# A change to a kernel

A Trainium2 kernel in Tile. Each change is traced through the code before it is run; then its result is given, and at the end why.

## The inputs

From the reference program:

~~~python
D_MODEL = 1024
BATCH = 1
SEQ = 2048
DEPTH = 1
N_HEADS = 16
HEAD_DIM = D_MODEL // N_HEADS
N_MIXERS = 2
CHUNK = 64
LEFT_CHUNKS = 8
BAND = (LEFT_CHUNKS + 1) * CHUNK
REL_CLIP = 128
N_REL = (CHUNK - 1) + REL_CLIP + 1
Q_BLOCK = 128
D_FF = int(math.ceil(D_MODEL * 8 / 3 / 256) * 256)
N_A_LAYERS = (DEPTH + N_MIXERS - 1) // N_MIXERS
RMS_EPS = 1e-6
kernel_name = "hybrid_chunkattn_stickbreak_trunk"
_drawn_inputs = setup_inputs
def setup_inputs(seed: int = 0) -> dict:
    key = jax.random.key(seed)
    ks = jax.random.split(key, 12)
    d, f = D_MODEL, D_FF
    nrm = lambda k, shape, fan: jax.random.normal(k, shape, jnp.float32) * (fan ** -0.5)
    gain = lambda k: 1.0 + 0.02 * jax.random.normal(k, (DEPTH, d), jnp.float32)
    return {
        "x": jax.random.normal(ks[0], (BATCH, SEQ, d), jnp.float32),
        "g_pre_mix": gain(ks[1]),
        "g_post_mix": gain(ks[2]),
        "w_qkv": nrm(ks[3], (DEPTH, d, 3 * d), d),
        "w_o": nrm(ks[4], (DEPTH, d, d), d),
        "rel_bias": 0.5 * jax.random.normal(ks[5], (N_A_LAYERS, N_HEADS, N_REL), jnp.float32),
        "g_pre_ffn": gain(ks[6]),
        "g_post_ffn": gain(ks[7]),
        "w_gate": nrm(ks[8], (DEPTH, d, f), d),
        "w_up": nrm(ks[9], (DEPTH, d, f), d),
        "w_down": nrm(ks[10], (DEPTH, f, d), f),
    }
def setup_inputs(seed=0):
    import zlib
    import numpy as np
    out = dict(_drawn_inputs(seed))
    spreads = {}
    factors = {'g_post_mix': 3.414, 'g_pre_ffn': 3.305, 'g_post_ffn': 4.957}
    for name, (base, spread) in spreads.items():
        noise = np.random.default_rng([zlib.crc32(name.encode()), seed]).standard_normal(out[name].shape)
        drawn = base * np.exp(spread * noise) if base else spread * noise
        out[name] = __import__('jax').numpy.asarray(drawn.astype(out[name].dtype))
    for name, factor in factors.items():
        out[name] = (out[name] * factor).astype(out[name].dtype)
    return out
~~~

## The kernel

This version passes the check below.

~~~python
from contextlib import ExitStack
import concourse.bass as bass
import concourse.tile as tile
from concourse import mybir
from concourse._compat import with_exitstack
from concourse.masks import make_identity
F32 = mybir.dt.float32
F32R = mybir.dt.float32r
AF = mybir.ActivationFunctionType
ALU = mybir.AluOpType
PSUM = bass.MemoryType.PSUM
DRAM = bass.MemoryType.DRAM
P = 128
D = 1024
SEQ = 2048
NH = 16
NPAIR = NH // 2
DFF = 2816
KT = D // P
HALF = 512
GROUP = 2 * HALF
NG = SEQ // GROUP
NF = DFF // P
LEFT = 4
N_REL = 192
EXT = 768
EPS = 1e-6
BIG = 1.0e38
C512 = 0.216
C256 = 0.110
QK_COST = 2 * KT * 3 * C512
V_COST = 4 * KT * 3 * C256
@with_exitstack
def trunk(
    ctx: ExitStack,
    tc: tile.TileContext,
    x: bass.AP,
    gains: bass.AP,
    w_a: bass.AP,
    w_o: bass.AP,
    rel_bias: bass.AP,
    w_gu: bass.AP,
    w_d: bass.AP,
    out: bass.AP,
):
    nc = tc.nc
    pe, act, dve, pool, sp = nc.tensor, nc.scalar, nc.vector, nc.gpsimd, nc.sync
    const = ctx.enter_context(tc.tile_pool(name="const", bufs=1))
    dram = ctx.enter_context(tc.tile_pool(name="dram", bufs=1, space=DRAM))
    wp = ctx.enter_context(tc.tile_pool(name="wp", bufs=2))
    hp = ctx.enter_context(tc.tile_pool(name="hp", bufs=2))
    xp = ctx.enter_context(tc.tile_pool(name="xp", bufs=2))
    ps = ctx.enter_context(tc.tile_pool(name="ps", bufs=2, space=PSUM))
    ident = const.tile([P, P], F32, name="ident")
    make_identity(nc, ident)
    neg_half = const.tile([P, 1], F32, name="neg_half")
    dve.memset(neg_half, -0.5)
    ones = const.tile([P, 1], F32, name="ones")
    dve.memset(ones, 1.0)
    gt = const.tile([P, 4, KT], F32, name="gt")
    sp.dma_start(gt, gains)
    PRE_MIX, POST_MIX, PRE_FFN, POST_FFN = range(4)
    x1_d = [dram.tile([P, KT, HALF], F32, name=f"x1_{i}") for i in range(2 * NG)]
    attn_d = [[dram.tile([P, HALF], F32, name=f"attn_{p}_{i}") for p in range(NPAIR)] for i in range(2 * NG)]
    khist_d = [[dram.tile([P, 2, HALF], F32, name=f"kh_{p}_{g}") for p in range(NPAIR)] for g in range(NG - 1)]
    vhist_d = [[dram.tile([P, 4, 256], F32, name=f"vh_{j}_{g}") for j in range(NPAIR // 2)] for g in range(NG - 1)]
    n_bounce = [0]
    ext_d = dram.tile([NH, EXT], F32, name="ext_d")
    with tc.tile_pool(name="extp", bufs=1) as extp:
        ext = extp.tile([NH, EXT], F32, name="ext")
        dve.memset(ext, 0.0)
        sp.dma_start(ext[:, 64 : 64 + N_REL], rel_bias)
        dve.tensor_copy(
            ext[:, 64 + N_REL :],
            ext[:, 63 + N_REL : 64 + N_REL].to_broadcast([NH, EXT - 64 - N_REL]),
        )
        sp.dma_start(ext_d, ext)
    plan = []
    for g in range(NG):
        plan += [w_a[n] for n in range(3 * NPAIR // 2)]
        plan += [w_o[c] for c in range(4)] * 2
    for g in range(NG):
        for c in range(NF // 2):
            plan += [w_gu[2 * c], w_gu[2 * c + 1], w_d[c]]
    ready = []
    def fetch():
        n = len(ready)
        if n == len(plan):
            return
        hi = wp.tile([P, 2048], F32R, tag="whi", name=f"whi_{n}")
        lo = wp.tile([P, 2048], F32R, tag="wlo", name=f"wlo_{n}")
        for c in range(2):
            s = slice(c * 1024, c * 1024 + 1024)
            raw = wp.tile([P, 1024], F32, tag="raw", name=f"raw_{n}_{c}", bufs=1)
            sp.dma_start(raw, plan[n][:, s])
            act.activation(hi[:, s], raw, AF.Copy)
            dve.tensor_tensor(lo[:, s], raw, hi[:, s].bitcast(F32), op=ALU.subtract)
        ready.append((hi, lo))
    taken = [0]
    def take(kk, ahead=True):
        n = taken[0]
        taken[0] += 1
        if len(ready) == n:
            fetch()
        if ahead:
            fetch()
        return tuple(w.rearrange("p (k c) -> p k c", k=kk) for w in ready[n])
    def products(pt, a_hi, a_lo, b_hi, b_lo, first, last):
        pe.matmul(pt, a_hi, b_hi, start=first, stop=False)
        pe.matmul(pt, a_hi, b_lo, start=False, stop=False)
        pe.matmul(pt, a_lo, b_hi, start=False, stop=last)
    def scratch(name):
        return xp.tile([P, 640], F32, tag="sc", name=name, bufs=4)
    def add_square(src, total, first, eng):
        if first:
            act.activation(total, src, AF.Square)
            return
        sq = scratch("sq")[:, :HALF]
        act.activation(sq, src, AF.Square)
        eng.tensor_tensor(total, total, sq, op=ALU.add)
    def rstd_rows(total, dst):
        pt = ps.tile([P, HALF], F32, tag="mm", name="pssq")
        for b in range(4):
            pe.matmul(pt[:, b : b + 1], total[:, b * P : b * P + P], ones, start=True, stop=True)
        m = const.tile([P, 4], F32, tag="ms", name="ms", bufs=2)
        dve.tensor_scalar(m, pt[:, 0:4], 1.0 / D, EPS, op0=ALU.mult, op1=ALU.add)
        r = const.tile([P, 4], F32, tag="rs", name="rs", bufs=2)
        pool.tensor_tensor(r, m, neg_half.to_broadcast([P, 4]), op=ALU.pow)
        d = dram.tile([4, P], F32, name=f"rstd_{n_bounce[0]}")
        n_bounce[0] += 1
        sp.dma_start(d.rearrange("b t -> t b"), r)
        e = d[0:1, 0:1]
        sp.dma_start(dst, bass.AP(tensor=e.tensor, offset=e.offset, ap=[[0, P], [1, HALF]]))
    class Prep:
        def __init__(self, src, gain):
            self.src, self.gain = src, gain
        def load(self, eng=None):
            t = xp.tile([P, 10 * HALF], F32, tag="big", name="prep", bufs=1)
            self.t = t.rearrange("p (k c) -> p k c", k=10)
            for k in range(KT):
                sp.dma_start(self.t[:, k, :], self.src[:, k, :])
                add_square(self.t[:, k, :], self.t[:, 8, :], k == 0, eng or pool)
        def rstd(self):
            rstd_rows(self.t[:, 8, :], self.t[:, 9, :])
        def write(self, name):
            ht = hp.tile([P, 2, KT, HALF], F32R, tag="ht", name=name)
            for k in range(KT):
                h = self.t[:, k, :]
                dve.scalar_tensor_tensor(
                    h, h, gt[:, self.gain, k : k + 1], self.t[:, 9, :], op0=ALU.mult, op1=ALU.mult
                )
                act.activation(ht[:, 0, k, :], h, AF.Copy)
                dve.tensor_tensor(ht[:, 1, k, :], h, ht[:, 0, k, :].bitcast(F32), op=ALU.subtract)
            return ht
    class Post:
        def __init__(self, y, nrm, gain, res, dst):
            self.y, self.gain, self.res, self.dst = y, gain, res, dst
            self.total = nrm
        def square(self, dt, src, eng=None):
            add_square(src, self.total, dt == 0, eng or pool)
        def rstd(self):
            rstd_rows(self.total, self.total)
        def write(self, eng=None):
            for dt in range(KT):
                y = self.y[dt]
                io = xp.tile([P, HALF], F32, tag="io", name="res", bufs=3)
                sp.dma_start(io, self.res[:, dt, :])
                dve.scalar_tensor_tensor(
                    y, y, gt[:, self.gain, dt : dt + 1], self.total, op0=ALU.mult, op1=ALU.mult
                )
                (eng or pool).tensor_tensor(io, io, y, op=ALU.add)
                sp.dma_start(self.dst[:, dt, :], io)
    heads = (slice(0, 64), slice(64, 128))
    phase = {}
    hts = {}
    ats = {}
    qs, ks, vs, bias = {}, {}, {}, {}
    def bias_tile(h):
        t = phase["ap"].tile([P, 640], F32, tag="bias", name=f"bias{h}", bufs=3)
        e = ext_d[h : h + 1, 0:1]
        sp.dma_start(t, bass.AP(tensor=e.tensor, offset=e.offset, ap=[[1, P], [1, 640]]))
        pool.memset(t[0:64, 0:64], -BIG)
        pool.memset(t[64:128, 576:640], -BIG)
        return t
    def v_job(g, s, j, whi, wlo):
        ap, ht = phase["ap"], hts[s]
        if s == 0 and g > 0:
            v = ap.tile([P, 4, 256], F32, tag="v", name=f"vh_{g}_{j}", bufs=5)
            sp.dma_start(v, vhist_d[g - 1][j])
            vs[g, -1, j] = v
        v = ap.tile([P, 4, 256], F32, tag="v", name=f"v_{g}_{s}_{j}", bufs=5)
        for t2 in range(2):
            pt = ps.tile([P, 2, 256], F32, tag="mm", name="pv_")
            for u in range(2):
                c = slice((2 * t2 + u) * P, (2 * t2 + u) * P + P)
                for k in range(KT):
                    products(
                        pt[:, u, :], ht[:, 0, k, c], ht[:, 1, k, c], whi[:, k, :], wlo[:, k, :],
                        k == 0, k == KT - 1,
                    )
                    yield 3 * C256
            act.activation(v[:, 2 * t2 : 2 * t2 + 2, :], pt, AF.Copy)
        vs[g, s, j] = v
        if s == 1 and g + 1 < NG:
            sp.dma_start(vhist_d[g][j], v)
    def qk_job(g, s, p, whi, wlo, middle=None, end=None):
        ap, ht = phase["ap"], hts[s]
        q = ap.tile([P, 3, HALF], F32R, tag="q", name=f"q_{g}_{s}_{p}", bufs=2)
        here = slice((s + 1) * HALF, (s + 2) * HALF)
        a, b = heads
        for which in range(2):
            pt = ps.tile([P, HALF], F32, tag="mm", name="pqk")
            c = slice(which * P, which * P + P)
            for k in range(KT):
                products(
                    pt, whi[:, k, c], wlo[:, k, c], ht[:, 0, k, :], ht[:, 1, k, :], k == 0, k == KT - 1
                )
                yield 3 * C512
                if which == 0 and k == KT // 2 and middle:
                    middle()
            if which == 0:
                act.activation(q[a, 0, :], pt[a, :], AF.Copy, scale=0.125)
                act.activation(q[b, 1, :], pt[b, :], AF.Copy, scale=0.125)
                for h, own in enumerate(heads):
                    dve.scalar_tensor_tensor(
                        q[own, 2, :], pt[own, :], 0.125, q[own, h, :].bitcast(F32),
                        op0=ALU.mult, op1=ALU.subtract,
                    )
                act.activation(q[b, 0, :], pt[a, :], AF.Copy, scale=0.125)
                act.activation(q[a, 1, :], pt[b, :], AF.Copy, scale=0.125)
            else:
                if end:
                    end()
                if s == 0:
                    kk = ap.tile([P, 2, 3 * HALF], F32R, tag="k", name=f"k_{g}_{p}", bufs=2)
                    ks[g, p] = kk
                    if g > 0:
                        sp.dma_start(kk[:, :, 0:HALF].bitcast(F32), khist_d[g - 1][p])
                kk = ks[g, p]
                for h, (own, other) in enumerate(((a, b), (b, a))):
                    act.activation(kk[own, h, here], pt[own, :], AF.Copy)
                    dve.tensor_tensor(
                        kk[other, h, here], pt[own, :], kk[own, h, here].bitcast(F32), op=ALU.subtract
                    )
        qs[g, s, p] = q
        if s == 1 and g + 1 < NG:
            sp.dma_start(khist_d[g][p], kk[:, :, here].bitcast(F32))
    class Attend:
        def __init__(self, g, s, p):
            self.g, self.s, self.p = g, s, p
            self.prev = (g, s) != (0, 0)
            self.sc = {}
            self.pT = None
        def blocks(self, ib):
            if not self.prev:
                return [(r, r) for r in range(ib + 1)]
            return [(r, 4 - ib + r if r <= ib else r - 1 - ib) for r in range(5)]
        def scores(self, ib):
            g, s, p = self.g, self.s, self.p
            ap = phase["ap"]
            if (g, p, "bias") not in bias:
                bias[g, p, "bias"] = [bias_tile(2 * p + h) for h in range(2)]
            q, kk = qs[g, s, p], ks[g, p]
            cols = slice(ib * P, ib * P + P)
            if self.prev:
                n, k0 = 640, s * HALF + ib * P
                cuts = [(P, 512, 768), (768, 1024, 1408)]
            else:
                n, k0 = (ib + 1) * P, HALF
                cuts = [(0, n), (512, 512 + n)]
            st = phase["psa"].tile([P, 3 * HALF], F32, tag="S", name="st", bufs=1)
            for h in range(2):
                own = heads[h]
                c0 = cuts[h][0]
                for a, b in zip(cuts[h][:-1], cuts[h][1:]):
                    key = slice(k0 + a - c0, k0 + b - c0)
                    pe.matmul(st[:, a:b], q[:, h, cols], kk[:, h, key], start=True, stop=False)
                    pe.matmul(st[:, a:b], q[own, 2, cols], kk[own, h, key], start=False, stop=True)
                sc = scratch("sc")
                nmax = ap.tile([P, 1], F32, tag="nmax", name="nmax", bufs=4)
                rows = ap.tile([P, 2], F32, tag="rows", name="rows", bufs=4)
                t = bias[g, p, "bias"][h]
                rev = t[:, n - 1 :: -1] if n == 640 else t[:, 0:n][:, ::-1]
                dve.tensor_tensor_reduce(
                    out=sc[:, :n], in0=st[:, c0 : c0 + n], in1=rev, scale=-1.0, scalar=3.0e38,
                    op0=ALU.add, op1=ALU.min, accum_out=nmax,
                )
                act.activation(
                    sc[:, :n], sc[:, :n], AF.Exp, bias=nmax, scale=-1.0, accum_out=rows[:, 0:1]
                )
                dve.reciprocal(rows[:, 1:2], rows[:, 0:1])
                pool.tensor_scalar(
                    sc[:, :n], sc[:, :n], rows[:, 1:2], 1.0, op0=ALU.mult, op1=ALU.mult
                )
                self.sc[ib, h] = sc
        def transposed(self, ib, fill):
            if self.pT is None:
                t = xp.tile([P, 10 * HALF], F32, tag="big", name="pT", bufs=1)
                self.pT = t.rearrange("p (h r q) -> p h r q", h=2, r=5)
            cols = slice(ib * P, ib * P + P)
            sc = [self.sc.pop((ib, h)) for h in range(2)]
            blocks = self.blocks(ib)
            for h in range(2):
                part = blocks[:4]
                tt = phase["psa"].tile([P, 4, P], F32, tag="tt", name="tt", bufs=2)
                for u, (r, b) in enumerate(part):
                    pe.transpose(tt[:, u, :], sc[h][:, b * P : b * P + P], ident)
                dst = self.pT[:, h, 0 : len(part), cols]
                if h == 0:
                    dve.tensor_copy(dst, tt[:, : len(part), :])
                else:
                    act.activation(dst, tt[:, : len(part), :], AF.Copy)
            fill()
            if self.prev:
                r, b = blocks[4]
                tt = phase["psa"].tile([P, 4, P], F32, tag="tt", name="tt", bufs=2)
                for h in range(2):
                    pe.transpose(tt[:, h, :], sc[h][:, b * P : b * P + P], ident)
                dve.tensor_copy(self.pT[:, :, 4, cols], tt[:, 0:2, :])
        def output(self):
            g, s, p = self.g, self.s, self.p
            j = p // 2
            cur = vs[g, s, j]
            before = (vs[g, 0, j] if s else vs.get((g, -1, j))) if self.prev else None
            terms = [(0, cur, 0, 0, HALF)]
            for r in range(1, 5 if self.prev else 4):
                if self.prev:
                    terms.append((r, before, r - 1, 0, r * P))
                if r < 4:
                    terms.append((r, cur, r, r * P, HALF))
            po = phase["psa"].tile([P, HALF], F32, tag="po", name="po", bufs=1)
            for n, (r, v, kb, c0, c1) in enumerate(terms):
                for h in range(2):
                    c = (p % 2) * P + h * 64
                    pe.matmul(
                        po[heads[h], c0:c1], v[:, kb, c : c + 64], self.pT[:, h, r, c0:c1],
                        start=n == 0, stop=n == len(terms) - 1,
                    )
            if p < NPAIR - 1:
                ot = xp.tile([P, HALF], F32, tag="io", name="ot", bufs=3)
                dve.tensor_copy(ot, po)
                sp.dma_start(attn_d[2 * g + s][p], ot)
            else:
                at = ats[g, s]
                act.activation(at[:, 0, p, :], po, AF.Copy)
                dve.tensor_tensor(at[:, 1, p, :], po, at[:, 0, p, :].bitcast(F32), op=ALU.subtract)
            said.add(("pv", g, s, p))
    def gather(g, s):
        at = hp.tile([P, 2, KT, HALF], F32R, tag="ht", name=f"at_{g}_{s}")
        for p in range(NPAIR - 1):
            a = xp.tile([P, HALF], F32, tag="io", name="al", bufs=3)
            sp.dma_start(a, attn_d[2 * g + s][p])
            act.activation(at[:, 0, p, :], a, AF.Copy)
            dve.tensor_tensor(at[:, 1, p, :], a, at[:, 0, p, :].bitcast(F32), op=ALU.subtract)
        ats[g, s] = at
    def o_half(g, s, at_step):
        while (g, s) not in ats:
            yield None
        at = ats[g, s]
        ap = phase["ap"]
        if s == 0:
            ys = [ap.tile([P, 2, HALF], F32, tag="v", name=f"y_{c}", bufs=5) for c in range(5)]
            y = [ys[n // 2][:, n % 2, :] for n in range(10)]
        else:
            ys = [
                ap.tile([P, 6 * HALF], F32, tag="k", name=f"y_{c}", bufs=2).rearrange("p (k c) -> p k c", k=6)
                for c in range(2)
            ]
            y = [ys[n // 6][:, n % 6, :] for n in range(10)]
        i = 2 * g + s
        post = Post(y[:KT], y[8], POST_MIX, x[i], x1_d[i])
        for dt in range(KT):
            if dt % 2 == 0:
                whi, wlo = take(KT)
            if dt in at_step:
                at_step[dt]()
            pt = ps.tile([P, HALF], F32, tag="mm", name="py")
            c = slice((dt % 2) * P, (dt % 2) * P + P)
            for k in range(KT):
                while k == KT - 1 and ("pv", g, s, NPAIR - 1) not in said:
                    yield None
                products(
                    pt, whi[:, k, c], wlo[:, k, c], at[:, 0, k, :], at[:, 1, k, :], k == 0, k == KT - 1
                )
                yield 3 * C512
            act.activation(y[dt], pt, AF.Copy)
            post.square(dt, pt)
        posts[g, s] = post
    def gate_up(f, s, whi, wlo, middle=None, end=None):
        pts = []
        for which in range(2):
            pt = ps.tile([P, HALF], F32, tag="mm", name="pgu")
            c = slice(which * P, which * P + P)
            for k in range(KT):
                products(
                    pt, whi[:, k, c], wlo[:, k, c], hts[s][:, 0, k, :], hts[s][:, 1, k, :],
                    k == 0, k == KT - 1,
                )
                yield 3 * C512
                if which == 0 and k == KT // 2 and middle:
                    middle()
            pts.append(pt)
        if end:
            end()
        fp = phase["fp"]
        if f % 2 == 0 and s == 0:
            phase["a_hi"] = fp.tile([P, 2, GROUP], F32R, tag="ahi", name=f"ahi_{f}", bufs=2)
            phase["a_lo"] = fp.tile([P, 2, GROUP], F32R, tag="alo", name=f"alo_{f}", bufs=2)
        a_hi, a_lo = phase["a_hi"], phase["a_lo"]
        a = scratch("a")[:, :HALF]
        act.activation(a, pts[0], AF.Silu)
        dve.tensor_tensor(a, a, pts[1], op=ALU.mult)
        cols = slice(s * HALF, s * HALF + HALF)
        act.activation(a_hi[:, f % 2, cols], a, AF.Copy)
        dve.tensor_tensor(a_lo[:, f % 2, cols], a, a_hi[:, f % 2, cols].bitcast(F32), op=ALU.subtract)
    def down(c, whi, wlo, accs, posts=None, at_step=None):
        a_hi, a_lo = phase["a_hi"], phase["a_lo"]
        for n in range(2 * KT):
            s, dt = (n // KT, n % KT) if posts else (n % 2, n // 2)
            if at_step and n in at_step:
                at_step[n]()
            cols = slice(s * HALF, s * HALF + HALF)
            d = slice(dt * P, dt * P + P)
            pt = phase["psf"].tile([P, HALF], F32, tag="pd", name="pd", bufs=6)
            for k in range(2):
                products(
                    pt, whi[:, k, d], wlo[:, k, d], a_hi[:, k, cols], a_lo[:, k, cols], k == 0, k == 1
                )
            yield 6 * C512
            acc = accs[dt][:, cols]
            if c == 0:
                dve.tensor_copy(acc, pt)
            else:
                dve.tensor_tensor(acc, pt, acc, op=ALU.add)
            if posts:
                posts[s].square(dt, acc, dve)
    def run(*steps):
        def go():
            for f in steps:
                f()
        return go
    def dense():
        preps = [Prep(x[s], PRE_MIX) for s in range(2)]
        preps[0].load(dve)
        fetch()
        preps[0].rstd()
        hts[0] = preps[0].write("h_0_0")
        preps[1].load(dve)
        def write(n, name):
            def go():
                hts[n] = preps[n].write(name)
            return go
        for g in range(NG):
            for p in range(NPAIR):
                qw = take(KT, ahead=p > 0)
                if p == 0:
                    vw = take(KT, ahead=False)
                    steps = (preps[1].rstd,), (write(1, f"h_{g}_1"),)
                    if g > 0:
                        last = posts[g - 1, 1]
                        steps = (last.rstd, preps[1].rstd), (last.write, write(1, f"h_{g}_1"))
                    yield from qk_job(g, 0, 0, *qw, middle=run(*steps[0]), end=run(*steps[1]))
                    said.add(("qk", g, 0, 0))
                    yield from v_job(g, 0, 0, *vw)
                    yield from qk_job(g, 1, 0, *qw)
                    said.add(("qk", g, 1, 0))
                    fetch()
                    yield from v_job(g, 1, 0, *vw)
                    continue
                for s in range(2):
                    yield from qk_job(g, s, p, *qw)
                    said.add(("qk", g, s, p))
                if p % 2 == 0:
                    vw = take(KT)
                    for s in range(2):
                        yield from v_job(g, s, p // 2, *vw)
            yield from o_half(g, 0, {})
            n = 2 * (g + 1)
            preps = (
                [Prep(x[n + s], PRE_MIX) for s in range(2)]
                if g + 1 < NG
                else [Prep(x1_d[s], PRE_FFN) for s in range(2)]
            )
            yield from o_half(
                g, 1,
                {
                    1: posts[g, 0].rstd, 2: posts[g, 0].write, 3: preps[0].load, 5: preps[0].rstd,
                    6: write(0, f"h_{g + 1}_0"), 7: preps[1].load,
                },
            )
        for g in range(NG):
            accs = None
            for c in range(NF // 2):
                last = c == NF // 2 - 1
                for f in (2 * c, 2 * c + 1):
                    w = take(KT)
                    hooks = [{}, {}]
                    if f == 0 and g == 0:
                        post = posts[NG - 1, 1]
                        hooks[0] = dict(
                            middle=run(post.rstd, preps[1].rstd),
                            end=run(post.write, write(1, "h2_0_1"), close_attention),
                        )
                    elif f == 0:
                        post = posts["f", g - 1, 1]
                        hooks[0] = dict(middle=post.rstd, end=run(post.write))
                    elif g + 1 < NG and f == NF - 2:
                        preps = [Prep(x1_d[2 * (g + 1) + s], PRE_FFN) for s in range(2)]
                        hooks[0] = dict(middle=preps[0].load)
                        hooks[1] = dict(end=preps[0].rstd)
                    elif g + 1 < NG and f == NF - 1:
                        hooks[0] = dict(end=write(0, f"h2_{g + 1}_0"))
                        hooks[1] = dict(end=preps[1].load)
                    for s in range(2):
                        yield from gate_up(f, s, *w, **hooks[s])
                if accs is None:
                    accs = [
                        phase["fp"].tile([P, GROUP], F32, tag=f"acc{dt}", name=f"acc_{g}_{dt}", bufs=1)
                        for dt in range(KT)
                    ]
                w = take(2)
                if not last:
                    yield from down(c, *w, accs)
                    continue
                mine = []
                for s in range(2):
                    nrm = phase["fp"].tile([P, HALF], F32, tag="nrm", name=f"nrm_{g}_{s}", bufs=2)
                    cols = slice(s * HALF, s * HALF + HALF)
                    mine.append(
                        Post(
                            [a[:, cols] for a in accs], nrm,
                            POST_FFN, x1_d[2 * g + s], out[2 * g + s],
                        )
                    )
                    posts["f", g, s] = mine[-1]
                steps = {10: mine[0].rstd, 12: mine[0].write}
                if g + 1 < NG:
                    steps[6] = preps[1].rstd
                    steps[8] = write(1, f"h2_{g + 1}_1")
                yield from down(c, *w, accs, mine, steps)
        end = posts["f", NG - 1, 1]
        end.rstd()
        end.write(dve)
    def open_ffn():
        phase["fp"] = stack_f.enter_context(tc.tile_pool(name="fp", bufs=2))
        phase["psf"] = stack_f.enter_context(tc.tile_pool(name="psf", bufs=2, space=PSUM))
    def close_attention():
        stack_a.close()
        open_ffn()
    said = set()
    posts = {}
    stack_a, stack_f = ExitStack(), ExitStack()
    ctx.enter_context(tc.manual_schedule(engines={mybir.EngineType.PE}))
    phase["ap"] = stack_a.enter_context(tc.tile_pool(name="ap", bufs=2))
    phase["psa"] = stack_a.enter_context(tc.tile_pool(name="psa", bufs=2, space=PSUM))
    work = dense()
    spent = [0.0]
    owed = [0.0]
    def fill(t):
        owed[0] += t
        while owed[0] > 0:
            c = next(work)
            if c is None:
                owed[0] = 0.0
                return
            spent[0] += c
            owed[0] -= c
    def until(key):
        while key not in said:
            c = next(work)
            assert c is not None, key
            spent[0] += c
            owed[0] -= c
    for g in range(NG):
        until(("qk", g, 0, 0))
        spent[0] = owed[0] = 0.0
        jobs = [Attend(g, i % 2, i // 2) for i in range(2 * NPAIR)]
        due, total = [], 0.0
        for p in range(NPAIR):
            seq = []
            if p == 0:
                seq = [("v", 0), ("qk", 1), ("v", 1)]
            else:
                seq = [("qk", 0), ("qk", 1)] + ([("v", 0), ("v", 1)] if p % 2 == 0 else [])
            for kind, s in seq:
                total += QK_COST if kind == "qk" else V_COST
                i = 2 * p + s
                due.append((4 * i - 1.4 if kind == "qk" else 4 * i + 4, total))
        slots = 8 * NPAIR
        for t in range(-1, slots):
            left = [(c - spent[0]) / max(d - t, 0.5) for d, c in due if c > spent[0]]
            rate = max(left + [3.8])
            if t + 1 < slots:
                job = jobs[(t + 1) // 4]
                until(("qk", g, job.s, job.p))
                job.scores((t + 1) % 4)
            fill(0.25 * rate)
            if t > 0 and t % 4 == 0:
                jobs[t // 4 - 1].output()
                i = t // 4 - 1
                fill(0.2 * rate)
            else:
                fill(0.2 * rate)
            if t >= 0:
                jobs[t // 4].transposed(t % 4, lambda: fill(0.15 * rate))
            fill(0.4 * rate)
            for s in range(2):
                if (g, s) not in ats and ("qk", g, s, NPAIR - 1) in said and ("pv", g, s, NPAIR - 2) in said:
                    gather(g, s)
        fill(2.0)
        jobs[-1].output()
    for c in work:
        pass
    stack_f.close()
_INS = ["x", "gains", "w_a", "w_o", "rel_bias", "w_gu", "w_d"]
def _layout(inputs):
    import numpy as np
    a = {k: np.asarray(v) for k, v in inputs.items()}
    def rows(w):
        return np.transpose(w.reshape(-1, P, w.shape[1]), (1, 0, 2))
    wqkv, wo, wg, wu, wd = (rows(a[n][0]) for n in ("w_qkv", "w_o", "w_gate", "w_up", "w_down"))
    slabs = []
    for p in range(NPAIR):
        slabs.append(
            np.concatenate([wqkv[:, :, P * p : P * p + P], wqkv[:, :, D + P * p : D + P * p + P]], axis=2)
        )
        if p % 2 == 0:
            c = 2 * D + P * p
            slabs.append(wqkv[:, :, c : c + 256])
    gu = [
        np.concatenate([wg[:, :, P * f : P * f + P], wu[:, :, P * f : P * f + P]], axis=2) for f in range(NF)
    ]
    gains = np.stack([a[n][0] for n in ("g_pre_mix", "g_post_mix", "g_pre_ffn", "g_post_ffn")])
    return {
        "x": np.transpose(a["x"].reshape(SEQ // HALF, HALF, KT, P), (0, 3, 2, 1)),
        "gains": np.transpose(gains.reshape(4, KT, P), (2, 0, 1)),
        "w_a": np.stack([s.reshape(P, 2048) for s in slabs]),
        "w_o": np.stack([wo[:, :, 256 * c : 256 * c + 256].reshape(P, 2048) for c in range(4)]),
        "rel_bias": a["rel_bias"].reshape(NH, N_REL),
        "w_gu": np.stack([s.reshape(P, 2048) for s in gu]),
        "w_d": np.stack([wd[:, 2 * c : 2 * c + 2, :].reshape(P, 2048) for c in range(NF // 2)]),
    }
def kernel(**inputs):
    import numpy as np
    import concourse.bacc as bacc
    from concourse.bass_utils import run_bass_kernel_spmd
    nc = bacc.Bacc("TRN2", target_bir_lowering=False, num_devices=1)
    arrays, args = {}, []
    laid = _layout(inputs)
    for name in _INS:
        v = np.ascontiguousarray(laid[name])
        arrays[f"in_{name}"] = v
        args.append(nc.dram_tensor(f"in_{name}", v.shape, mybir.dt.from_np(v.dtype), kind="ExternalInput").ap())
    out = nc.dram_tensor("out_dram", (SEQ // HALF, P, KT, HALF), F32, kind="ExternalOutput").ap()
    with tile.TileContext(nc) as tc:
        trunk(tc, *args, out)
    r = run_bass_kernel_spmd(nc, [arrays], core_ids=[0])
    y = r.results[0]["out_dram"]
    return np.ascontiguousarray(np.transpose(y, (0, 3, 2, 1))).reshape(1, SEQ, D)
~~~

## The check

Each version is built for the chip and then run in the instruction-level simulator with its race detector on. The run must end, and the outputs must be finite and agree with the reference within bounds. A version can fail by a data race, a semaphore race, a deadlock, NaN or inf, wrong values, a read of memory that it has not written, or a refusal by the build. The simulator fills memory that was never written with NaN and refuses most reads of bytes that still belong to an earlier tile. Tile gives a tile its slot at its first write; tiles of one tag take their slots in the order in which the code first writes them, while other ready work may be reordered; a deadlock over slots is found when the kernel is built.

## Change 1, to the kernel above

~~~diff
--- before.py
+++ after.py
@@ -119,11 +119,12 @@
         act.activation(sq, src, AF.Square)
         eng.tensor_tensor(total, total, sq, op=ALU.add)
     def rstd_rows(total, dst):
-        pt = ps.tile([P, HALF], F32, tag="mm", name="pssq")
+        pt = ps.tile([P, 4, P], F32, tag="mm", name="pssq")
         for b in range(4):
-            pe.matmul(pt[:, b : b + 1], total[:, b * P : b * P + P], ones, start=True, stop=True)
+            pe.transpose(pt[:, b, :], total[:, b * P : b * P + P], ident)
         m = const.tile([P, 4], F32, tag="ms", name="ms", bufs=2)
-        dve.tensor_scalar(m, pt[:, 0:4], 1.0 / D, EPS, op0=ALU.mult, op1=ALU.add)
+        dve.reduce_sum(m, pt, axis=mybir.AxisListType.X)
+        dve.tensor_scalar(m, m, 1.0 / D, EPS, op0=ALU.mult, op1=ALU.add)
         r = const.tile([P, 4], F32, tag="rs", name="rs", bufs=2)
         pool.tensor_tensor(r, m, neg_half.to_broadcast([P, 4]), op=ALU.pow)
         d = dram.tile([4, P], F32, name=f"rstd_{n_bounce[0]}")
@@ -205,7 +206,7 @@
             sp.dma_start(vhist_d[g][j], v)
     def qk_job(g, s, p, whi, wlo, middle=None, end=None):
         ap, ht = phase["ap"], hts[s]
-        q = ap.tile([P, 3, HALF], F32R, tag="q", name=f"q_{g}_{s}_{p}", bufs=2)
+        q = ap.tile([P, 4, HALF], F32R, tag="q", name=f"q_{g}_{s}_{p}", bufs=2)
         here = slice((s + 1) * HALF, (s + 2) * HALF)
         a, b = heads
         for which in range(2):
@@ -219,15 +220,13 @@
                 if which == 0 and k == KT // 2 and middle:
                     middle()
             if which == 0:
-                act.activation(q[a, 0, :], pt[a, :], AF.Copy, scale=0.125)
-                act.activation(q[b, 1, :], pt[b, :], AF.Copy, scale=0.125)
                 for h, own in enumerate(heads):
+                    act.activation(q[a, h, :], pt[own, :], AF.Copy, scale=0.125)
                     dve.scalar_tensor_tensor(
-                        q[own, 2, :], pt[own, :], 0.125, q[own, h, :].bitcast(F32),
+                        q[a, 2 + h, :], pt[own, :], 0.125, q[a, h, :].bitcast(F32),
                         op0=ALU.mult, op1=ALU.subtract,
                     )
-                act.activation(q[b, 0, :], pt[a, :], AF.Copy, scale=0.125)
-                act.activation(q[a, 1, :], pt[b, :], AF.Copy, scale=0.125)
+                    act.activation(q[b, h, :], pt[own, :], AF.Copy, scale=0.125)
             else:
                 if end:
                     end()
@@ -237,10 +236,10 @@
                     if g > 0:
                         sp.dma_start(kk[:, :, 0:HALF].bitcast(F32), khist_d[g - 1][p])
                 kk = ks[g, p]
-                for h, (own, other) in enumerate(((a, b), (b, a))):
-                    act.activation(kk[own, h, here], pt[own, :], AF.Copy)
+                for h, own in enumerate(heads):
+                    act.activation(kk[a, h, here], pt[own, :], AF.Copy)
                     dve.tensor_tensor(
-                        kk[other, h, here], pt[own, :], kk[own, h, here].bitcast(F32), op=ALU.subtract
+                        kk[b, h, here], pt[own, :], kk[a, h, here].bitcast(F32), op=ALU.subtract
                     )
         qs[g, s, p] = q
         if s == 1 and g + 1 < NG:
@@ -261,7 +260,7 @@
             if (g, p, "bias") not in bias:
                 bias[g, p, "bias"] = [bias_tile(2 * p + h) for h in range(2)]
             q, kk = qs[g, s, p], ks[g, p]
-            cols = slice(ib * P, ib * P + P)
+            low, cols = heads[0], slice(ib * P, ib * P + P)
             if self.prev:
                 n, k0 = 640, s * HALF + ib * P
                 cuts = [(P, 512, 768), (768, 1024, 1408)]
@@ -270,12 +269,13 @@
                 cuts = [(0, n), (512, 512 + n)]
             st = phase["psa"].tile([P, 3 * HALF], F32, tag="S", name="st", bufs=1)
             for h in range(2):
-                own = heads[h]
                 c0 = cuts[h][0]
                 for a, b in zip(cuts[h][:-1], cuts[h][1:]):
                     key = slice(k0 + a - c0, k0 + b - c0)
                     pe.matmul(st[:, a:b], q[:, h, cols], kk[:, h, key], start=True, stop=False)
-                    pe.matmul(st[:, a:b], q[own, 2, cols], kk[own, h, key], start=False, stop=True)
+                    pe.matmul(st[:, a:b], q[low, 2 + h, cols], kk[low, h, key], start=False, stop=True)
+            for h in range(2):
+                c0 = cuts[h][0]
                 sc = scratch("sc")
                 nmax = ap.tile([P, 1], F32, tag="nmax", name="nmax", bufs=4)
                 rows = ap.tile([P, 2], F32, tag="rows", name="rows", bufs=4)
~~~

### Trace

1. The hunks in order.
   - `rstd_rows`: `pt` becomes `[P, 4, P]` F32 under PSUM tag "mm". Four `pe.transpose` calls replace four one-column matmuls. `dve.reduce_sum` writes `m`, which is then scaled in place.
   - `qk_job`: `q` grows from 3 to 4 planes (tag "q", bufs 2).
   - q evacuation: high part at `q[a, h]`, low part at `q[a, 2 + h]`, copy of the high part at `q[b, h]`.
   - k evacuation: high part at `kk[a, h]`, low part at `kk[b, h]`, for both heads.
   - `scores`: the second matmul reads `q[low, 2 + h]` and `kk[low, h]`. The head loop splits in two, so all matmuls into `st` come before the softmax of either head.

2. Does the new `pt` fit its slot? It takes 4 × 128 × 4 = 2048 bytes, one bank, the same as `[P, HALF]`. PSUM during attention is mm 2 + S 3 + tt 2 + po 1 = 8 banks, as before.

3. Does the reduction mean the same thing? The old column b held, at partition t, the sum over i of `total[i, 128b+t]`. The transpose puts `total[i, 128b+t]` at `pt[t, b, i]`. Summing the innermost axis gives `m[t, b]` with the same value. Shapes are `[128, 4, 128]` to `[128, 4]`. The transpose takes F32 data, F32 `ident` and an F32 PSUM output, the same form as `pe.transpose(tt[:, u, :], ..., ident)`. `m` then carries mean plus EPS into the `pow`, all F32.

4. Each of the four transposes may clear written-bits of the whole bank. None accumulates onto another, and the Trainium skill's PSUM page says clearing affects bits, not data, so the earlier columns remain readable by the vector engine. The reduce takes one PSUM input. Its read follows all four writes of the tile, which Tile orders. The in-place `tensor_scalar` on `m` is a read-after-write that Tile also tracks. `ones` is now written and never read, which harms nothing.

5. Is there still room in SBUF? Per partition:
   - wp: 16384 + 16384 + 4096 = 36864.
   - hp: 2 × 32768 = 65536.
   - xp: 10240 + 20480 + 6144 = 36864.
   - These make 139264.
   - ap now: bias 7680, v 20480, q 2 × 8192 = 16384, k 24576, making 69120, plus `nmax` and `rows` at 48 bytes unpadded.
   - const: 512 + 4 + 4 + 128 + 32 + 32 = 712.
   - Total 139264 + 69120 + 48 + 712 = 209144 against about 212992 (208 KiB).

   The margin is 3848 bytes. If each small slot is padded to 128 bytes, const is 1408 and `nmax` plus `rows` is 1024, giving 210816, still 2176 under. The feed-forward phase of the passing code already needs fp = 16384 + 16384 + 32768 + 4096 = 69632, more than 69120, on the same base. The space holds.

6. The q values, h = 0: `pt[0:64]` goes rounded into `q[0:64, 0]`. The vector engine puts 0.125·pt minus that into `q[0:64, 2]`. The copy goes to `q[64:128, 0]`. For h = 1, `pt[64:128]` goes to `q[0:64, 1]`, `q[0:64, 3]` and `q[64:128, 1]`. Shifting 64 partitions between input and output already occurs in the old `act.activation(q[b, 0, :], pt[a, :], ...)`.

7. Is the vector instruction legal for h = 1? Its `in0` is `pt[64:128]` in PSUM and its `in1` is `q[0:64, 1]` in SBUF, so the inputs start in different quadrants. The vector engine page describes the refusal (NCC_IBIR297) as comparing start partitions of SBUF inputs, and the hang as needing two SBUF tensor inputs. Here only one input is in SBUF, and the scalar 0.125 is an immediate. The k subtraction for h = 1 has the same pattern: `pt[64:128]` with `kk[0:64, 1]`, output `kk[64:128, 1]`. One PSUM input each also satisfies the one-PSUM-input limit. This is a new operand pairing, and the stated rules admit it.

8. Is anything read that was not written? `q[64:128, 2:4]` is never written. The readers are the vector subtraction, which reads `q[a, h, :]` just after it is written, `q[:, h, cols]` with h in 0, 1, whose both halves are written, and `q[low, 2 + h, cols]`, whose lower half is written. No DMA or other statement reads `q` whole, so the gap stays unread.

9. The k tile: `kk[a, h, here]` and `kk[b, h, here]` cover all partitions for both heads. `khist_d` stores `kk[:, :, here]` and the g = 1 load returns it in the same layout. For g = 0, s = 0, `self.prev` is false and keys begin at column 512. For s = 1, ib = 3, keys run from 896 to 1536. Columns 0:512 are read only when g = 1, after their load.

10. The score sum: the 128-row product gives q_hi·k_hi + q_hi·k_lo. The second, on 64 rows, gives q_lo·k_hi. That is the same three-term product for both heads; previously h = 1 held the high k in the upper half. Lengths are 384, 256, 256, 384, and 128 to 512 without history; each fits a bank and both operands start at partition 0.

11. The moved matmuls: with history, h = 0 writes 128:512 (bank 0) and 512:768 (bank 1); h = 1 writes 768:1024 (bank 1) and 1024:1408 (bank 2). Could the `start=True` at 768 damage 512:768? That group has already issued its `stop=True` matmul, and PE matmuls complete in order, so only bits of a finished group are cleared. Head 0's vector read now falls after the write at 768 in traced order, and Tile orders the same-bank pair.

12. Could the reordering produce a slot cycle? The PE sequence under `manual_schedule` is the same: the four products of head 0, then those of head 1. The change removes a PE wait on head 0's vector read. `sc`, `nmax` and `rows` are still first written for h = 0, then h = 1. `st` is released after both vector reads, as before. The h = 1 matmuls do not depend on any `sc` slot, so no cycle is added. In `rstd_rows` the "mm" requests occur at the same places.

13. Names: `low` comes from `heads[0]` before the inner loop rebinds `a, b`; the second loop recomputes `c0` and no longer needs `own`.

14. No fault is found. The riskiest access is the vector subtraction with PSUM partitions 64:128 against SBUF partitions 0:64; that only one operand lies in SBUF closes it. The forecast is a pass, with a builder check on mixed input partitions the main remaining doubt.

Verdict before the run: it passes the check (chance of passing: 85 in 100).

### Result

The version passed the check.

## Why change 1 passed

A near version failed with a data race:

~~~text
PsumBankConflict: PSUM bank conflict (core 0): PE WRITE(st_675) and the earlier PE WRITE(st_675) both use PSUM bank 3, partitions 0-31, and nothing orders them: the earlier instruction is PE instruction #256 and engine PE is only synchronized with PE instructions through #228. PSUM collision: two Tensor Engine matmuls from different row tiles (stationary operands at SBUF partitions 0 and 64, tiling mode 64x128) write the same PSUM bank quadrant (partitions 0-127 and 0-127) without ordering. The PE array runs different row tiles of one tiling mode concurrently; on trn2 this is NRT error 1004 (PSUM_COLLISION) at 4 or more fp32 columns per matmul and silently wrong sums at 1-2 columns.
[cut]
~~~

From that version to this one (the hunks that bear on the fault; one other is left out):

~~~diff
--- before.py
+++ after.py
@@ -206,5 +207,5 @@
     def qk_job(g, s, p, whi, wlo, middle=None, end=None):
         ap, ht = phase["ap"], hts[s]
-        q = ap.tile([P, 3, HALF], F32R, tag="q", name=f"q_{g}_{s}_{p}", bufs=2)
+        q = ap.tile([P, 4, HALF], F32R, tag="q", name=f"q_{g}_{s}_{p}", bufs=2)
         here = slice((s + 1) * HALF, (s + 2) * HALF)
         a, b = heads
@@ -220,13 +221,11 @@
                     middle()
             if which == 0:
-                act.activation(q[a, 0, :], pt[a, :], AF.Copy, scale=0.125)
-                act.activation(q[b, 1, :], pt[b, :], AF.Copy, scale=0.125)
                 for h, own in enumerate(heads):
+                    act.activation(q[a, h, :], pt[own, :], AF.Copy, scale=0.125)
                     dve.scalar_tensor_tensor(
-                        q[own, 2, :], pt[own, :], 0.125, q[own, h, :].bitcast(F32),
+                        q[a, 2 + h, :], pt[own, :], 0.125, q[a, h, :].bitcast(F32),
                         op0=ALU.mult, op1=ALU.subtract,
                     )
-                act.activation(q[b, 0, :], pt[a, :], AF.Copy, scale=0.125)
-                act.activation(q[a, 1, :], pt[b, :], AF.Copy, scale=0.125)
+                    act.activation(q[b, h, :], pt[own, :], AF.Copy, scale=0.125)
             else:
                 if end:
@@ -238,8 +237,8 @@
                         sp.dma_start(kk[:, :, 0:HALF].bitcast(F32), khist_d[g - 1][p])
                 kk = ks[g, p]
-                for h, (own, other) in enumerate(((a, b), (b, a))):
-                    act.activation(kk[own, h, here], pt[own, :], AF.Copy)
+                for h, own in enumerate(heads):
+                    act.activation(kk[a, h, here], pt[own, :], AF.Copy)
                     dve.tensor_tensor(
-                        kk[other, h, here], pt[own, :], kk[own, h, here].bitcast(F32), op=ALU.subtract
+                        kk[b, h, here], pt[own, :], kk[a, h, here].bitcast(F32), op=ALU.subtract
                     )
         qs[g, s, p] = q
@@ -262,5 +261,5 @@
                 bias[g, p, "bias"] = [bias_tile(2 * p + h) for h in range(2)]
             q, kk = qs[g, s, p], ks[g, p]
-            cols = slice(ib * P, ib * P + P)
+            low, cols = heads[0], slice(ib * P, ib * P + P)
             if self.prev:
                 n, k0 = 640, s * HALF + ib * P
@@ -271,10 +270,9 @@
             st = phase["psa"].tile([P, 3 * HALF], F32, tag="S", name="st", bufs=1)
             for h in range(2):
-                own = heads[h]
                 c0 = cuts[h][0]
                 for a, b in zip(cuts[h][:-1], cuts[h][1:]):
                     key = slice(k0 + a - c0, k0 + b - c0)
                     pe.matmul(st[:, a:b], q[:, h, cols], kk[:, h, key], start=True, stop=False)
-                    pe.matmul(st[:, a:b], q[own, 2, cols], kk[own, h, key], start=False, stop=True)
+                    pe.matmul(st[:, a:b], q[low, 2 + h, cols], kk[low, h, key], start=False, stop=True)
             for h in range(2):
                 c0 = cuts[h][0]
~~~

The weakest place is the middle bank of `st`. With history, head 0 ends at `(P, 512, 768)` and head 1 begins at 768, so 512:768 and 768:1024 share one 2 KiB bank. The split head loop issues head 1's matmuls before head 0's vector read.

In the kernel before the change, `q[own, 2, cols]` put head 1's second product on partitions 64:128 too. There, head 0's `dve.tensor_tensor_reduce` on `st` stood between the heads, and Tile's same-bank ordering made the PE wait for it.

The near version has the split loop but keeps `q[own, 2, cols], kk[own, h, key]`. Its message reports two PE writes to `st_675` in bank 3 with stationary operands at partitions 0 and 64, mode 64x128. They are likely head 0's second product in 512:768 and head 1's in 768:1024.

This version uses `q[low, 2 + h, cols], kk[low, h, key]` with `low` = `heads[0]`. Both 64-row products sit in the row tile at partition 0, so no pair of different row tiles remains. The fourth plane and the rewritten q and k evacuations put the right values there.

The rule is in the message and on the Trainium skill's PSUM page: different row tiles may not write one bank at once, and software must order them. The pass alone proves nothing on silicon.

On a chip. No chip run of this version is shown, and a pass in the simulator leaves that open.

The trace in hindsight. The forecast was right, but the trace never asked about row tiles. Step 10 holds the saving fact, "both operands start at partition 0", used only for the sum. Step 11 found the shared bank and, between the two heads' matmuls, asked only about written-bits; its "PE matmuls complete in order" does not exclude the collision between row tiles. Step 12 noted the removed PE wait but weighed it only for slots.

False: step 12, "the four products of head 0", holds with history only; without it one interval per head gives two. Step 14, "The riskiest access is the vector subtraction": it is the pair of 64-row products in the middle bank.

Step 5's byte sums recount correctly. The pass settles, for this build and simulator, the doubt over input partitions in step 7 and the space in step 5.

To carry over. When a change removes an engine's read between two groups of matmuls with fewer than 128 rows into one PSUM bank, check that their stationary operands start at the same partition, or that something still orders them.
